# A change to a kernel

A Trainium2 kernel in raw Bass. Each change is traced through the code before it is run; then its result is given, and at the end why.

## The inputs

From the reference program:

~~~python
D_MODEL = 1024
BATCH = 1
SEQ = 1024
DEPTH = 1
CHUNK = 64
HEAD_DIM = 64
A_Q_HEADS = 8
A_KV_HEADS = 2
A_GROUP = A_Q_HEADS // A_KV_HEADS
A_WINDOW = 128
A_BAND = A_WINDOW // CHUNK
B_HEADS = 8
B_LEFT_CHUNKS = 8
B_BAND = B_LEFT_CHUNKS + 1
B_REL_CLIP = 256
T5_BUCKETS = 32
T5_MAX_DIST = 128
D_FF = 4 * D_MODEL
EPS = 1e-6
SCALE = HEAD_DIM ** -0.5
NEG = -1e30
A_Q_W = A_Q_HEADS * HEAD_DIM
A_KV_W = A_KV_HEADS * HEAD_DIM
B_W = B_HEADS * HEAD_DIM
MIX_W = A_Q_W + B_W
IN_W = A_Q_W + 2 * A_KV_W + 3 * B_W
kernel_name = "hybrid_swa_sink_chunked_relbias_block"
_drawn_inputs = setup_inputs
def setup_inputs(seed: int = 0) -> dict:
    key = jax.random.key(seed)
    ks = jax.random.split(key, 14)
    f32 = jnp.float32
    nrm = lambda k, shp, sc: jax.random.normal(k, shp, f32) * sc
    return {
        "x": nrm(ks[0], (BATCH, SEQ, D_MODEL), 1.0),
        "w_in": nrm(ks[1], (DEPTH, D_MODEL, IN_W), D_MODEL ** -0.5),
        "b_in": nrm(ks[2], (DEPTH, IN_W), 0.02),
        "w_out": nrm(ks[3], (DEPTH, MIX_W, D_MODEL), MIX_W ** -0.5),
        "sinks": nrm(ks[4], (DEPTH, A_Q_HEADS), 0.5),
        "t5_bias": nrm(ks[5], (T5_BUCKETS, A_Q_HEADS), 0.2),
        "rel_table": nrm(ks[6], (DEPTH, 2 * B_REL_CLIP + 1, B_HEADS), 0.2),
        "g_pre_mix": 1.0 + nrm(ks[7], (DEPTH, D_MODEL), 0.05),
        "g_post_mix": 1.0 + nrm(ks[8], (DEPTH, D_MODEL), 0.05),
        "g_pre_mlp": 1.0 + nrm(ks[9], (DEPTH, D_MODEL), 0.05),
        "g_post_mlp": 1.0 + nrm(ks[10], (DEPTH, D_MODEL), 0.05),
        "w_up": nrm(ks[11], (DEPTH, D_MODEL, D_FF), D_MODEL ** -0.5),
        "w_down": nrm(ks[12], (DEPTH, D_FF, D_MODEL), D_FF ** -0.5),
    }
def setup_inputs(seed=0):
    import zlib
    import numpy as np
    out = dict(_drawn_inputs(seed))
    spreads = {}
    factors = {'sinks': 8.0}
    for name, (base, spread) in spreads.items():
        noise = np.random.default_rng([zlib.crc32(name.encode()), seed]).standard_normal(out[name].shape)
        drawn = base * np.exp(spread * noise) if base else spread * noise
        out[name] = __import__('jax').numpy.asarray(drawn.astype(out[name].dtype))
    for name, factor in factors.items():
        out[name] = (out[name] * factor).astype(out[name].dtype)
    return out
~~~

## The kernel

This version passes the check below. Parts that the changes do not touch are left out, as marked.

~~~python
import math
from contextlib import ExitStack
import numpy as np
import concourse.bass as bass
from concourse import mybir
P = 128
D = 1024
SEQ = 1024
T = SEQ // P
KT = D // P
HD = 64
FF = 4 * D
# ... lines 13 to 17 left out
FC = 256
NCH = FF // FC
FIRST_TILES = 3
FILL_TILES = 10
VW = 640
VH = VW // 2
A_STEPS = 4 * T
STEPS = 8 * T
LATE_TILE = 2 * T - 2
V_HALVES = 2 * (T - 2)
HALVES = V_HALVES + 2 * FILL_TILES
LATE = 54
# ... lines 30 to 39 left out
HALF = SEQ // 2
KH = KT // 2
# ... lines 42 to 45 left out
MADE = {cp: n + 1 for n, cp in enumerate(SEQUENCE)}
# ... lines 47 to 59 left out
A_KEYS, B_KEYS = 2, 5
# ... lines 61 to 73 left out
PARTS = ((5, 4, 6), (5, 6, 7), (5, 7, 8), (6, 4, 6), (6, 6, 8), (7, 4, 8), (4, 4, 8), (3, 4, 8))
# ... lines 75 to 82 left out
def keys_of(n):
    return min(n % T + 1, B_KEYS)
def columns_of(n):
    return (64 if place(n)[1] == 0 else 0), 3 * 64
def paired(n):
    return A_STEPS + 2 <= n < PAIRED and n % T < 4
# ... lines 89 to 104 left out
    return done + 3
def chunks_of(n):
# ... lines 107 to 117 stand in the diff
KX = KT - len(EXCHANGED)
SPLIT_WITH = ((), (1,), (2,), (3, 4), (5,), (6,), (7,), ())
# ... lines 120 to 124 left out
def blocks_squared(k):
# ... lines 126 to 140 stand in the diff
    by_act = chunks_of(n)[c][2]
    return (0 if by_act else len(TURNED_A)) + sum(d[2] == by_act for m in range(n) for d in chunks_of(m)) + sum(d[2] == by_act for d in chunks_of(n)[:c + 1])
def copies(n, by_act):
    return (0 if by_act else len(TURNED_A)) + sum(c[2] == by_act for m in range(n + 1) for c in chunks_of(m))
CHUNK_BANKS = chunk_banks()
# ... lines 146 to 155 left out
def build(nc, x, w_in, b_in, w_out, sinks, t5, rel, g_pre_mix, g_post_mix, g_pre_mlp, g_post_mlp,
# ... lines 157 to 159 left out
    def sb(name, kb, shape, dt=F32):
        return nc.alloc_sbuf_tensor_at(name, shape, dt, offset=base + int(kb * 1024))
    def sem(name):
        return ctx.enter_context(nc.semaphore(name))
# ... lines 164 to 170 stand in the diff
        ak_lo = sb("ak_lo", 104, [P, SEQ], F32R)
        aq_hi, aq_lo = ([sb(f"{n}{s}", at + 4 * i, [P, SEQ], F32R) for s, at in enumerate((108, 184, 192, 138.25))]
                        for i, n in enumerate(("aq_hi", "aq_lo")))
        bias_b = sb("bias_b", 116, [P, 2, 2, B_KEYS * P])
        bias_a = [sb(f"bias_a{p // 2}", at, [P, 2, 2, 3 * 64])[:, p % 2]
                  for q, at in ((0, 122), (2, 129.0625)) for p in (q, q + 1)]
# ... lines 177 to 189 stand in the diff
        w1_raw = sb("w1_raw", 64, [P, KT, FIRST_TILES * P])
# ... lines 191 to 253 left out
        ident = sb("ident", 206.5, [P, P])
# ... lines 255 to 260 left out
        ss1, std1, var1, ya1, rs1 = (small[:, 42 + 8 * n:50 + 8 * n] for n in range(5))
        nmax, rsum, rinv = ([small[:, at + 4 * n:at + 4 * n + 4] for at in (82, 124)] for n in range(3))
# ... lines 263 to 266 left out
        ps = ctx.enter_context(nc.psum_tensor("ps", [P, 8, 512], F32))
# ... lines 268 to 276 left out
        def load_first_weights(eng, g):
            k0, k1 = ((0, 1), (1, 3), (3, KT))[g]
            eng.dma_start(w1_raw[:, k0:k1, 0:P], w_in[AK, :, k0:k1, :]).then_inc(s_w1[g], 16)
            for hh in range(2):
# ... lines 281 to 283 left out
                else:
                    for p in range(2):
                        at = P + P * p + 64 * hh
# ... lines 287 to 290 left out
        def blocks(ap):
            return ap.rearrange("p (k n) -> p k n", n=P)
# ... lines 293 to 301 left out
        def bias_of(e):
            at = (13, 1, 3, 2, 4)[e] if e < 5 else 5 + (e - 5) // 2 + 4 * is_key(e)
# ... lines 304 to 313 left out
        def score_of(n, hh):
            if n < A_STEPS:
                c0, c1 = columns_of(n)
                return ps[:, 2 * (n // 2 % 2) + hh, n % 2 * 256:n % 2 * 256 + c1 - c0]
            w = keys_of(n) * P
            off = 512 - w // 2 if w > 512 else 512 if paired(n) and n % 2 else 0
            return two(2 * hh)[:, off:off + w]
        def first_probs(r):
            return prob_a[r % 2 if r >= AHEAD else 0]
        def turn(r):
            return r % 2 if T <= r < 2 * T else 0
        def prob_of(n, hh):
            return prob_b[:, 2 * (n % 2) + hh]
        def prob_t(n, hh):
            return probT_b[:, 2 * (n % 2) + hh]
        def chunk_copy(n, c):
            first, count, by_act = chunks_of(n)[c]
            nk = keys_of(n)
# ... lines 332 to 347 stand in the diff
        vrow = nc.dram_tensor("value_bias_row", (5, P), F32).ap()
        x1_dram = nc.dram_tensor("x1_rows", (SEQ, D), F32).ap()
        h_dram = nc.dram_tensor("h2_row_tiles", (TURNED, P, D), F32).ap()
# ... lines 351 to 361 stand in the diff
        s_sc = sem("sink_columns_ready")
# ... lines 363 to 371 left out
        s_sq = sem("squares_ready")
# ... lines 373 to 380 stand in the diff
        s_v01 = sem("first_values_done")
        s_first = sem("first_halves_done")
        s_fill = sem("fill_halves_done")
        s_vst = sem("value_halves_stored")
# ... lines 385 to 393 left out
        s_nm = sem("negmax_ready")
# ... lines 395 to 400 stand in the diff
        s_pv = sem("pv_done")
        s_mix = sem("mix_stored")
# ... lines 403 to 507 left out
        def _(sp):
            def load_x(k):
                src = x[:, k * P:(k + 1) * P].rearrange("(t p) n -> p t n", p=P)
                if k:
                    sp.dma_start(xraw[:, k], src).then_inc(s_in[k], 16)
                else:
                    sp.dma_start(xraw[:, 0, 0:4], src[:, 0:4]).then_inc(s_in[0], 16)
                    sp.dma_start(g1, g_pre_mix).then_inc(s_g1, 16)
                    sp.dma_start(xraw[:, 0, 4:8], src[:, 4:8]).then_inc(s_x0, 16)
# ... lines 517 to 524 left out
            def load_bias(p):
                s = p % 2
                for hh in range(2):
                    if p < 4:
                        sp.dma_start(bias_a[p][:, hh],
                                     bass.AP(a_rep.tensor, (p + 4 * hh) * P * LA + P - 1 + 64, [[LA - 1, P], [1, 3 * 64]])
                                     ).then_inc(s_bl[s], 16)
                    else:
                        sp.dma_start(bias_b[:, s, hh],
                                     bass.AP(b_rep.tensor, (2 * (p - 4) + hh) * P * LB + P - 1, [[LB - 1, P], [1, B_KEYS * P]])
                                     ).then_inc(s_bl[s], 16)
            def load_fill(j):
                if j == 0:
                    sp.wait_ge(s_sq, blocks_squared(KT - 1))
                else:
                    sp.wait_ge(s_fill, V_HALVES + 2 * (j - 1))
                s = j % 2
                if j < 2:
                    p = j + 2
                    for hh in range(2):
                        sp.dma_start(w_raw[s][:, :, 64 * hh:64 * hh + 64],
                                     w_in[p // 2 + 2 * hh, :, :, 64 * (p % 2):64 * (p % 2) + 64]).then_inc(s_win[s], 16)
                else:
                    sp.dma_start(w_raw[s][:], w_in[(BQ, BK)[j % 2] + j // 2 - 1]).then_inc(s_win[s], 16)
            def replicate_bias(h):
                sp.dma_start(b_rep[h], bass.AP(bdram.tensor, h * (LA + LB) + LA, [[0, P], [1, LB]])).then_inc(s_rep, 16)
            def exchange_probs(r):
# ... lines 552 to 554 left out
                sp.wait_ge(s_p, 4 * r + 4)
                sp.dma_start(p_dram[m], first_probs(r).rearrange("p h n -> p (h n)")).then_inc(s_hst, 16)
                sp.wait_ge(s_hst, 48 + 16 * (m + 1))
                rows = p_dram[m].rearrange("(c j) (h a i) -> a j h c i", c=4, a=4, i=32)
# ... lines 559 to 564 stand in the diff
                else:
                    load_x(k)
# ... lines 567 to 580 left out
            sp.dma_start(bv[:], bass.AP(vrow.tensor, 0, [[0, P], [1, VW]])).then_inc(s_bv, 16)
            sp.wait_ge(s_rowst, 32)
            sp.dma_start(a_rep, bass.AP(bdram.tensor, 0, [[LA + LB, 8], [0, P], [1, LA]])).then_inc(s_rep, 16)
            load_fill(0)
            sp.wait_ge(s_rep, 16)
# ... lines 586 to 590 left out
            load_bias(2)
            load_bias(3)
            def shift_values(g):
                first, end = ((1, 3), (3, 6), (6, T))[g]
# ... lines 595 to 602 stand in the diff
                if r == 2:
                    shift_values(1)
# ... lines 605 to 607 left out
            load_fill(1)
# ... lines 609 to 615 left out
            sp.wait_ge(s_rep, 16 + 16 * 8)
# ... lines 617 to 619 left out
            load_fill(4)
            for r in range(10, 2 * T):
                exchange_probs(r)
            load_fill(5)
# ... lines 624 to 637 stand in the diff
                    sp.dma_start(wo_raw[0:64, k], w_out[64 * k:64 * k + 64, :]).then_inc(s_in[k], 16)
# ... lines 639 to 641 left out
            sp.wait_ge(s_et, 2 * (FIRST_TILES + FILL_TILES))
            sp.dma_start(gy[:], bass.AP(g_post_mix.tensor, 0, [[0, P], [1, D]])).then_inc(s_gy, 16)
            sp.dma_start(up_raw[0][:], w_up[0]).then_inc(s_up[0], 16)
            sp.wait_ge(s_pv, STEPS)
# ... lines 646 to 700 left out
            def load_down_weights(i):
# ... lines 702 to 707 left out
                src = (w_down[c, :, 1, 0:HALF], w_down[c, :, 0, HALF:D], w_down[c, :, 1, HALF:D])[kind]
# ... lines 709 to 867 left out
        def _(act):
# ... lines 869 to 885 left out
            def value_hi(k):
                act.wait_ge(s_vs[k], 16)
                nc.scalar.activation(wv_hi[k][:], wv_raw[k][:], ACT.Copy).then_inc(s_wvhi, 1)
            def first_hi(k):
                act.wait_ge(s_w1[(k >= 1) + (k >= 3)], 80 if k else 48)
                nc.scalar.activation(w1_hi[:, k], w1_raw[:, k], ACT.Copy).then_inc(s_w1hi, 1)
            act.wait_ge(s_g1, 16)
            for k in range(KT):
# ... lines 894 to 901 left out
                else:
# ... lines 903 to 905 left out
                    nc.scalar.activation(x_hi[:, k], column(k), ACT.Copy, scale=g1[:, k:k + 1]).then_inc(s_xhi, 1)
# ... lines 907 to 910 left out
                if k == KT - 1:
# ... lines 912 to 914 left out
                    nc.scalar.activation(std1, ss1, ACT.Sqrt, bias=epsc, scale=1.0 / D).then_inc(s_std1, 1)
# ... lines 916 to 918 left out
                    last.then_inc(s_rcol, 1)
            def tile_hi(i):
# ... lines 921 to 926 left out
                nc.scalar.activation(tile_buffers(e)[0][:, h * 512:h * 512 + 512], tmp[:, i % 2], ACT.Identity,
                                     bias=bias_of(e)).then_inc(s_ehi, 1)
            value_hi(4)
            act.wait_ge(s_rowp, 1)
            nc.scalar.activation(rrow[:], two(6), ACT.Copy).then_inc(s_row, 1)
# ... lines 932 to 934 left out
            for i in range(2 * FIRST_TILES):
# ... lines 936 to 942 stand in the diff
                nc.scalar.activation(dst, src, ACT.Copy).then_inc(s_pta, 1)
            def exp(n, hh):
# ... lines 945 to 958 stand in the diff
                both = rounds[0] // T == rounds[-1] // T
                for part in (rounds,) if both else ([r] for r in rounds):
                    p, t, at = 2 * (part[0] // T), part[0] % T, (part[0] + 1) % 2 * 256
                    last = nc.scalar.activation(
                        mix[:, 0, t:t + len(part), p:p + 2],
                        ps[:, 7, at:at + 256 * len(part)].rearrange("p (q k n) -> p q k n", q=len(part), k=2), ACT.Copy)
                last.then_inc(s_mix, 1)
# ... lines 966 to 972 stand in the diff
            def mix_hi(pos):
                nc.scalar.activation(blocks4(mixr_hi, pos), mix[:, :, ORDER[pos]], ACT.Copy).then_inc(s_mh, 1)
            def splits(n):
                for j in range(FILL_TILES):
                    if split_step(j) == n:
                        act.wait_ge(s_win[j % 2], 32 + 16 * (j // 2))
                        nc.scalar.activation(wf_hi[j % 2][:], w_raw[j % 2][:], ACT.Copy).then_inc(s_whi0, 1)
# ... lines 980 to 995 left out
            for n in range(2 * T, A_STEPS, 4):
# ... lines 997 to 1005 left out
                if chunks_of(n + 1):
# ... lines 1007 to 1010 left out
                splits(n + 3)
# ... lines 1012 to 1019 stand in the diff
                    tiles_hi(halves_done(n - 1))
                if n < STEPS and not (paired(n) and n % 2):
# ... lines 1022 to 1027 stand in the diff
                if paired(n) and n % 2:
                    for m in (n - 1, n):
                        if chunks_of(m)[0][2]:
                            copy_chunk(m, 0)
                if 1 <= n <= STEPS:
                    for c in range(0 if n >= LATE else 1, len(chunks_of(n - 1))):
# ... lines 1034 to 1041 left out
                if n == STEPS - 2:
                    act.wait_ge(s_mix, 16)
                    mix_hi(0)
            def group0_hi(pos):
# ... lines 1046 to 1055 left out
                nc.scalar.activation(b1_hi[:, :, j * P:(j + 1) * P], raw[:, j % 2], ACT.Copy).then_inc(s_b1hi, 1)
# ... lines 1057 to 1068 left out
            def b_hi_part(n):
                p, first, end = PARTS[n]
# ... lines 1071 to 1083 left out
            def w_hi(c, ps_):
                s = c % 2
                w = up_raw[s]
                for p in ps_:
                    if p in (1, 2, 4):
                        act.wait_ge(s_up[s], 16 * (c // 2 + 1))
                        src = {1: w[:, 0:KH, 0:P], 2: w[:, KH:KT, 0:P], 4: w[:, KH:KT, P:FC]}[p]
                    else:
                        act.wait_ge(s_wsum, sum_at(c, p))
                        src = wc_raw[s][p][:]
# ... lines 1094 to 1264 left out
        def _(dve):
# ... lines 1266 to 1281 left out
            for k in range(KT):
# ... lines 1283 to 1291 left out
                else:
# ... lines 1293 to 1300 left out
                    if k == KT - 1:
                        dve.wait_ge(s_ss1, len(EXCHANGED))
                        nc.vector.tensor_reduce(out=quarters[:], in_=parts[:].rearrange("p k c -> p c k"),
                                                axis=mybir.AxisListType.X, op=ALU.add).then_inc(s_ss1, 1)
# ... lines 1305 to 1314 left out
                elif k == KT - 1:
# ... lines 1316 to 1327 left out
                    last.then_inc(s_rcol, 1)
                    for n in range(5):
                        value_lo(n)
            def tile_scaled(i):
                e, h = half_tile(i)
                if i < 2 * FIRST_TILES:
                    dve.wait_ge(s_first, i + 1)
                    bank = 2 * e + h
                else:
                    dve.wait_ge(s_fill, V_HALVES + i - 2 * FIRST_TILES + 1)
                    bank = fill_bank(V_HALVES + i - 2 * FIRST_TILES)
# ... lines 1339 to 1343 left out
            def tile_lo(i):
# ... lines 1345 to 1352 left out
                nc.vector.scalar_tensor_tensor(out=lo[:, cols], in0=tmp[:, i % 2], scalar=bias_of(e),
# ... lines 1354 to 1361 stand in the diff
            dve.wait_ge(s_const, 192)
            nc.vector.tensor_scalar(bcol[:, 1:9], bcol[:, 1:9], -SCALE, None, ALU.mult).then_inc(s_bsc, 1)
            nc.vector.tensor_scalar(sink, sink, -1.0, None, ALU.mult).then_inc(s_sink, 1)
# ... lines 1365 to 1375 left out
            def scores_a(n):
                r = n // 2
                p, t = place(n)
                c0, c1 = columns_of(n)
# ... lines 1380 to 1383 left out
                elif n % 2 == 0:
                    dve.wait_ge(s_p, 2 * n if r < T else 4 * max(T, r - 1))
                for hh in range(2):
                    slot = 2 * (n % 2) + hh
                    if hh == 0:
                        dve.wait_ge(s_qk, n + (2 if n % 2 == 0 else 1))
                    at = 6 + 4 * turn(r) + slot
                    nc.vector.memset(spare[:, at:at + 1], 0.0)
                    nc.vector.tensor_tensor_reduce(
                        score_a[turn(r)][:, slot, c0:c1], score_of(n, hh), bias_a[p][:, hh, c0:c1], 1.0,
                        sink[:, p + 4 * hh:p + 4 * hh + 1], ALU.add, ALU.min, nmax[turn(r)][:, slot:slot + 1]
                        ).then_inc(s_nm, 1)
            def turn_a(r):
# ... lines 1397 to 1400 left out
                if r >= 2:
                    dve.wait_ge(s_pv, 2 * r - 2)
                nc.vector.transpose(probT_a[r % 2].rearrange("p h n -> p (h n)"),
                                    first_probs(r).rearrange("p h n -> p (h n)")).then_inc(s_ptd, 1)
            def normalize_a(n):
                r = n // 2
                dve.wait_ge(s_exp, 4 * r + 4)
                nc.vector.reciprocal(rinv[turn(r)], rsum[turn(r)]).then_inc(s_ri, 4)
# ... lines 1409 to 1411 left out
                elif former >= 0:
                    dve.wait_ge(s_pt, chunks_until(2 * former + 2))
                dve.wait_ge(s_ri, 4 * r + 4)
                prob = first_probs(r)
                score, scale = score_a[turn(r)], rinv[turn(r)].unsqueeze(2).to_broadcast([P, 4, P])
                if place(n)[1] == 0:
                    nc.vector.tensor_tensor(prob[:], score[:, :, 64:192], scale, ALU.mult).then_inc(s_p, 4)
                else:
                    nc.vector.tensor_tensor(prob[0:64], score[0:64, :, 0:P], scale[0:64], ALU.mult)
                    nc.vector.tensor_tensor(prob[64:P], score[64:P, :, 64:192], scale[64:P], ALU.mult).then_inc(s_p, 4)
            def scores(n):
                p, t = n // T, n % T
                c0 = first_column(n)
                c1 = B_KEYS * P
                if t == 0:
                    dve.wait_ge(s_bm, p + 1)
                if n == A_STEPS:
                    dve.wait_ge(s_p, 2 * A_STEPS)
                elif n > A_STEPS:
                    dve.wait_ge(s_pt, chunks_until(n - 1))
                for hh in range(2):
# ... lines 1433 to 1447 stand in the diff
                nc.vector.tensor_scalar(prob_of(n, hh)[:, c0:c1], prob_of(n, hh)[:, c0:c1], rinv[0][:, at:at + 1],
                                        None, ALU.mult).then_inc(s_p, 1)
            def copy_chunk(n, c):
                dve.wait_ge(s_pt, chunks_until(n) + c + 1)
                if n >= 2:
# ... lines 1453 to 1458 stand in the diff
                        copy_chunk(n, c)
# ... lines 1460 to 1523 left out
                splits(n + 3)
# ... lines 1525 to 1530 stand in the diff
                    take_low(done)
                if n >= LATE or n == A_STEPS + 2:
                    copies_of(n - 1)
                if paired(n) and n % T == 2:
                    scores(n + 1)
                if n < STEPS and not (paired(n) and n % 2):
                    for hh in range(2):
                        normalize(n, hh)
                if n < LATE and n != A_STEPS + 2 and not paired(n - 1):
                    copies_of(n - 1)
                if paired(n) and n % T == 0:
                    scores(n + 1)
                if paired(n) and n % 2 == 0:
                    for hh in range(2):
                        normalize(n + 1, hh)
                if paired(n) and n % 2:
# ... lines 1547 to 1601 left out
            def b_lo_part(n):
                p, first, end = PARTS[n]
# ... lines 1604 to 1612 left out
            def w_lo(c, ps_):
                s = c % 2
                w = up_raw[s]
                for p in ps_:
                    src = {1: w[:, 0:KH, 0:P], 2: w[:, KH:KT, 0:P], 4: w[:, KH:KT, P:FC]}[p] if p in (1, 2, 4) else wc_raw[s][p][:]
# ... lines 1618 to 1912 left out
        def _(pe):
# ... lines 1914 to 2018 left out
            def scores_a(n):
# ... lines 2020 to 2024 left out
                if n >= 4 and n % 2 == 0:
                    pe.wait_ge(s_nm, 2 * n - 4)
# ... lines 2027 to 2034 left out
            def transposes_a(n):
                if n // 2 in TURNED_A:
                    return
                bank, former = CHUNK_BANKS[n + 1, 0]
                if former is not None:
                    pe.wait_ge(s_pta, copied(*former))
                pe.wait_ge(s_p, 2 * n + 4)
                for hh in range(2):
                    for i in range(2):
                        at = (2 * hh + i) * P
                        last = pe.transpose(ps[:, bank, at:at + P], first_probs(n // 2)[:, 2 * i + hh], ident[:])
                last.then_inc(s_pt, 1)
            def weigh_a(n):
# ... lines 2048 to 2052 left out
                if r < T:
                    pe.wait_ge(s_vst, 2 * t + 2)
                    if t:
                        pe.wait_ge(s_tab, 32 if t < 3 else 64 if t < 6 else 96)
# ... lines 2057 to 2068 stand in the diff
                p, t = n // T, n % T
                nk = keys_of(n)
                first = (t + 1 - nk) * P
                if t == 0:
# ... lines 2073 to 2078 stand in the diff
                width = nk * P // parts
                for c in range(parts):
                    keys = slice(first + c * width, first + (c + 1) * width)
                    for i, (q, k) in enumerate(((qh, kh), (qh, kl), (ql, kh))):
                        for hh in range(2):
                            rows = slice(64 * hh, 64 * hh + 64)
# ... lines 2085 to 2087 left out
            def transposes(n, c):
                start, count, by_act = chunks_of(n)[c]
                nk = keys_of(n)
                bank, former = CHUNK_BANKS[n, c]
                c0 = first_column(n)
                if former is None:
                    if bank == 4:
# ... lines 2095 to 2106 stand in the diff
                nk = keys_of(n)
# ... lines 2108 to 2121 stand in the diff
                for blk in range(2):
                    pe.matmul(ps[:, blk, :], mixr_hi[:, 1, k], wo_hi[:, k, blk * 512:blk * 512 + 512],
                              start=(k == 0), stop=False)
            for n in range(0, A_STEPS, 4):
# ... lines 2126 to 2131 left out
                first, end = filled(n - 1), filled(n + 3)
                for m in range(first, end):
                    if n and m == first + 2:
                        transposes_a(n - 2)
                    if m == first + (14 if n < 12 else 7):
                        transposes_a(n)
# ... lines 2138 to 2146 stand in the diff
                    scores(n + 1)
                if n == A_STEPS:
                    weigh_a(n - 6)
                    weigh_a(n - 4)
                    for m in range(first, end):
# ... lines 2152 to 2155 left out
                if n == A_STEPS + 1:
                    weigh_a(n - 3)
                if paired(n) and n % 2:
                    for c in range(len(chunks_of(n - 1))):
                        transposes(n - 1, c)
# ... lines 2161 to 2179 stand in the diff
                    first_out(0)
                    first_out(1)
            first_out(2)
            weigh(STEPS - 1)
# ... lines 2184 to 2251 left out
            def product(c, p, between=None):
                s = c % 2
                pe.wait_ge(s_wlo[s], weights_at(c, p))
                at = MADE[c, p] - 1
# ... lines 2256 to 2382 left out
~~~

## The check

Each version is built for the chip and then run in the instruction-level simulator with its race detector on. The run must end, and the outputs must be finite and agree with the reference within bounds. A version can fail by a data race, a semaphore race, a deadlock, NaN or inf, wrong values, a read of memory that it has not written, or a refusal by the build. The simulator fills memory that was never written with NaN and refuses most reads of bytes that still belong to an earlier tile. The race detector takes semaphore waits and drains, with what follows from them, as order. Queue order serves between TensorE's matmuls and transposes, except in the row-tile case below; on another engine it does not order a compute instruction's write after an earlier compute instruction's read, whatever the distance. It also counts as data races, when nothing orders them, two engines on one PSUM bank and 32-partition quadrant, reads included; two matmuls from different row tiles of one tiling mode into one bank and quadrant; and two Pool instructions in which different Q7 cores both read or both write the same 16 partitions, the cores being counted from each operand's start partition. A wait on an engine's compute instruction covers its earlier compute instructions. Most reads of SBUF or PSUM bytes last written under another tensor's name are refused, padding included.

## Change 1, to the kernel above

~~~diff
--- before.py
+++ after.py
@@ -107,11 +107,25 @@
     nk = keys_of(n)
     if n < A_STEPS:
         return [(0, 4, True)] if n % 2 and n // 2 not in TURNED_A else []
-    if paired(n) and nk <= 2:
-        return [(0, 2 * nk, nk == 1)]
+    if turned_b(n):
+        return [(nk, nk, True)] if nk < B_KEYS else [(nk, 4, True), (nk + 4, 1, False)]
     if nk < B_KEYS:
         return [(0, nk, True), (nk, nk, False)]
     return [(0, 4, True), (4, 4, True), (8, 2, n >= LATE - 1)]
+TURNED_B = range(A_STEPS + 2, LATE - 2)
+def turned_b(n):
+    return n in TURNED_B
+def turns_until(n):
+    return min(max(n - TURNED_B[0], 0), len(TURNED_B))
+def weigh_bank(n):
+    return 5 if n // 4 in (9, 11) else 7
+def weighed_in(n):
+    if n < A_STEPS + 3 or n < LATE and n % 2 == 0:
+        return ()
+    if n < LATE:
+        return {A_STEPS + 3: (n - 3, n - 2), A_STEPS + 5: (n - 3,)}.get(n, (n - 4, n - 3))
+    return {LATE: (n - 3,), LATE + 1: (n - 3, n - 2)}.get(n, (n - 2,))
+MIX_STORES = {A_STEPS + 8: 8, A_STEPS + 12: 9, A_STEPS + 16: 10, A_STEPS + 20: 11, LATE + 1: 12, LATE + 4: 13, LATE + 8: 14, LATE + 12: 15}
 def fill_bank(m):
     return 4 + m % 2 if m < SINGLE else 4
 EXCHANGED = (4, 5, 6, 7)
@@ -126,15 +140,21 @@
     return rows_squared(k) + k - EXCHANGED[0] + 1
 def chunks_until(n):
     return sum(len(chunks_of(m)) for m in range(n))
+def chunk_column(n, c):
+    if not turned_b(n):
+        return 0
+    return P if n % T == 1 else 0
 def chunk_banks():
     banks, last = {}, {}
     for n in range(STEPS):
         for c in range(len(chunks_of(n))):
             if n >= LATE - 1:
                 bank = (6, 4, 5)[(len(banks) + A_STEPS // 2) % 3]
+            elif turned_b(n):
+                bank = 6
             else:
-                bank = 6 if n < A_STEPS else 5 if paired(n) and n % T == 1 else (6, 5, 6)[c]
-            banks[n, c] = bank, last.get(bank)
+                bank = 6 if n < A_STEPS else (6, 5, 6)[c]
+            banks[n, c] = bank, last.get(bank) if chunk_column(n, c) != P else None
             last[bank] = n, c
     return banks
 def copied(n, c):
@@ -164,7 +184,7 @@
     with ctx:
         x_hi = sb("x_hi", 0, [P, KT, SEQ], F32R)
         x_lo = sb("x_lo", 32, [P, KT, SEQ], F32R)
-        v_tok = sb("v_tok", 64, [P, T, VW])
+        v_tok = sb("v_tok", 64, [P, VW // 64, T, 64])
         q_hi, q_lo, k_hi, k_lo = ([sb(f"{n}{s}", 84 + 16 * s + 4 * i, [P, SEQ], F32R) for s in range(2)]
                                   for i, n in enumerate(("bq_hi", "bq_lo", "bk_hi", "bk_lo")))
         ak_hi = sb("ak_hi", 100, [P, SEQ], F32R)
@@ -177,13 +197,14 @@
         score_a = [sb(f"score_a{n}", at, [P, 4, 3 * 64 + 1]) for n, at in enumerate((126.03125, 122))]
         prob_a = [sb(f"prob_a{n}", at, [P, 4, P]) for n, at in enumerate((132.0625, 204))]
         probT_a = [sb(f"probT_a{n}", at, [P, 4, P]) for n, at in enumerate((134.0625, 136.0625))]
-        v_odd = (sb("v_odd0", 125.03125, [P, 2, P]), sb("v_odd1", 166.25, [P, 3, P]), sb("v_odd2", 121, [P, 2, P]))
+        v_odd = (sb("v_odd0", 125.03125, [P, 2, 2, 64]), sb("v_odd1", 166.25, [P, 2, 3, 64]), sb("v_odd2", 121, [P, 2, 2, 64]))
         prob_b = sb("prob_b", 126.0625, [P, 4, B_KEYS * P])
         probT_b = sb("probT_b", 136.0625, [P, 4, B_KEYS * P])
         tmp = sb("tmp", 146.25, [P, 2, 512])
         w_raw, wf_lo, wf_hi = ([sb(f"{n}{s}", 150.25 + 8 * s + at, [P, KT, P], dt) for s in range(2)]
                                for n, at, dt in (("w_raw", 0, F32), ("wf_lo", 0, F32R), ("wf_hi", 4, F32R)))
         mix = sb("mix", 168, [P, 2, T, 4, P])
+        turn_in = [sb(f"turn_in{n}", at, [P, B_KEYS * P]) for n, at in enumerate((64, 204))]
         rrow = sb("rrow", 200, [P, SEQ])
         bv = sb("bv", 204, [P, VW])
         xraw = sb("xraw", 168, [P, KX, T, P])
@@ -332,16 +353,33 @@
             if n < A_STEPS:
                 return probT_a[n // 2 % 2].rearrange("p h n -> p (h n)"), ps[:, CHUNK_BANKS[n, c][0], :]
             heads = probT_b[:, 2 * (n % 2):2 * (n % 2) + 2]
-            out = ps[:, CHUNK_BANKS[n, c][0], 0:count * P]
+            at = chunk_column(n, c)
+            out = ps[:, CHUNK_BANKS[n, c][0], at:at + count * P]
+            if turned_b(n):
+                return heads[:, 1, first % nk * P:(first % nk + count) * P], out
             if nk == B_KEYS:
                 return heads.rearrange("p h n -> p (h n)")[:, first * P:(first + count) * P], out
             nh = count // nk
             return heads[:, first // nk:first // nk + nh, 0:nk * P], out.rearrange("p (h n) -> p h n", h=nh)
         def odd_values(t):
             g = (t >= 3) + (t >= 6)
-            return v_odd[g][:, t - (1, 3, 6)[g]]
+            return v_odd[g][:, :, t - (1, 3, 6)[g]]
         def first_column(n):
             return (B_KEYS - keys_of(n)) * P
+        def exchanged(n):
+            return s_pld[n % 2], pld0[n % 2] + 64 * (-(-turns_until(n + 1) // 2))
+        def sent_probs(n):
+            return prob_of(n, 0)[:, 0:keys_of(n) * P]
+        def quarters_first(ap):
+            return ap.rearrange("p (a k i) -> p k a i", a=4, i=32)
+        def key_blocks(ap):
+            return ap.rearrange("p (k a i) -> p k a i", a=4, i=32)
+        def weighed_probs(n, hh, k):
+            if hh == 0 and turned_b(n):
+                return prob_t(n, hh)[:, 0:keys_of(n) * P].rearrange("p (c k j) -> p k c j", c=4, j=32)[:, k]
+            return prob_t(n, hh)[:, k * P:(k + 1) * P]
+        def probs_made(n, hh):
+            return 2 * n + hh + 1 - turns_until(n + 1)
         bdram = nc.dram_tensor("bias_rows", (8, LA + LB), F32).ap()
         a_rep = nc.dram_tensor("bias_a_rep", (8, P, LA), F32).ap()
         b_rep = nc.dram_tensor("bias_b_rep", (8, P, LB), F32).ap()
@@ -351,11 +389,11 @@
         p_dram = nc.dram_tensor("prob_round_tiles", (len(TURNED_A), P, 4 * P), F32).ap()
         s_const = sem("const_landed")
         s_g1 = sem("g1_landed")
-        s_tab = sem("value_halves_landed")
+        s_tab = sem("value_halves_landed_then_even_probs_exchanged")
         s_rows = sem("bias_rows_ready")
         s_rowst = sem("bias_rows_stored")
         s_bv = sem("value_biases_turned_stored_then_landed")
-        s_rep = sem("bias_rows_replicated")
+        s_rep = sem("bias_rows_replicated_then_odd_probs_exchanged")
         s_id = sem("ones_ident_cleared_then_sel_ready")
         s_bsc = sem("query_biases_scaled")
         s_sink = sem("sink_ready")
@@ -373,8 +411,8 @@
         s_ss1 = sem("block_squares_reduced_parts_added_quarters_added_then_sumsq_ready")
         s_std1 = sem("std1_ready")
         s_ch1 = sem("rstd1_step")
-        s_rcol = sem("rstd_columns_ready")
-        s_rowp = sem("rstd_rows_ready")
+        s_rcol = sem("rstd_columns_ready_then_probs_turned")
+        s_rowp = sem("rstd_rows_then_exchanged_probs_ready")
         s_row = sem("rstd_rows_copied")
         s_wvhi = sem("value_weights_hi_ready")
         s_wvlo = sem("value_weights_lo_ready")
@@ -395,6 +433,9 @@
         s_exp = sem("exp_ready")
         s_ri = sem("rowsum_inverted")
         s_p = sem("probs_ready")
+        s_pb, pb0 = s_rowp, 1
+        s_tb, tb0 = s_rcol, 2
+        s_pld, pld0 = (s_tab, s_rep), (96, 144)
         s_pt = sem("probs_transposed")
         s_pta = sem("probsT_by_act")
         s_ptd = sem("probsT_by_dve")
@@ -559,6 +600,18 @@
                 for a in range(4):
                     sp.dma_start(first_probs(r)[32 * a:32 * a + 32].rearrange("j h (c i) -> j h c i", c=4), rows[a]
                                  ).then_inc(s_hb[m % 2], 16)
+            def exchange_step(n):
+                if not turned_b(n):
+                    return
+                m = keys_of(n) * 32
+                sp.wait_ge(s_pb, pb0 + turns_until(n + 1))
+                if n < TURNED_B[2]:
+                    sp.wait_ge(s_pv, A_STEPS)
+                else:
+                    sp.wait_ge(s_tb, tb0 + turns_until(n - 1))
+                for a in range(4):
+                    sp.dma_start(turn_in[n % 2][32 * a:32 * a + 32, 0:4 * m].rearrange("j (c m) -> j c m", c=4),
+                                 sent_probs(n)[:, a * m:a * m + m]).then_inc(s_pld[n % 2], 16)
             for k in range(KT):
                 if k in EXCHANGED:
                     load_x_blocks(k)
@@ -595,8 +648,8 @@
                 sp.wait_ge(s_vst, 2 * end - 1)
                 if g:
                     sp.wait_ge(s_tab, 32 * g)
-                sp.dma_start(v_odd[g][0:64], v_tok[64:P, first - 1:end - 1, 0:P]).then_inc(s_tab, 16)
-                sp.dma_start(v_odd[g][64:P], v_tok[0:64, first:end, 0:P]).then_inc(s_tab, 16)
+                sp.dma_start(v_odd[g][0:64], v_tok[64:P, 0:2, first - 1:end - 1]).then_inc(s_tab, 16)
+                sp.dma_start(v_odd[g][64:P], v_tok[0:64, 0:2, first:end]).then_inc(s_tab, 16)
             shift_values(0)
             for r in range(4):
                 exchange_probs(r)
@@ -624,14 +677,13 @@
             sp.wait_ge(s_nm, 8 * T)
             sp.wait_ge(s_pv, A_STEPS)
             load_bias(5)
-            load_fill(6)
-            load_fill(7)
-            sp.wait_ge(s_nm, 10 * T)
-            load_bias(6)
-            load_fill(8)
-            load_fill(9)
-            sp.wait_ge(s_nm, 12 * T)
-            load_bias(7)
+            for n in range(A_STEPS + 1, LATE):
+                exchange_step(n)
+                if n % T == T - 1:
+                    sp.wait_ge(s_nm, 2 * n + 2)
+                    load_bias(n // T + 2)
+                elif n % 4 == 1 and n // 4 - 2 < FILL_TILES:
+                    load_fill(n // 4 - 2)
             sp.wait_ge(s_fill, HALVES)
             for k in range(KT):
                 if k < 4:
@@ -936,7 +988,7 @@
                 tile_hi(i)
             nc.scalar.activation(spare[:, 3:4], epsc, ACT.Exp)
             def copy_chunk(n, c):
-                act.wait_ge(s_pt, chunks_until(n) + c + 1)
+                act.wait_ge(s_pt, chunks_until(n) + c + (2 if turned_b(n) and n % T == 0 else 1))
                 if n >= 4:
                     act.wait_ge(s_pv, n - 3 if n < A_STEPS else n - 1)
                 dst, src = chunk_copy(n, c)
@@ -945,14 +997,22 @@
                 act.wait_ge(s_nm, 2 * n + hh + 1)
                 slot = 2 * (n % 2) + hh
                 if n < A_STEPS:
-                    buf, c0 = score_a[turn(n // 2)], columns_of(n)[0]
+                    src = dst = score_a[turn(n // 2)][:, slot, columns_of(n)[0]:]
                     act.wait_ge(s_sc, n // 2 + 1)
-                else:
-                    buf, c0 = prob_b, first_column(n)
+                elif hh == 0 and turned_b(n):
+                    src, dst = key_blocks(score_of(n, 0)), quarters_first(sent_probs(n))
+                    if turned_b(n - 2):
+                        act.wait_ge(*exchanged(n - 2))
+                else:
+                    src = dst = prob_of(n, hh)[:, first_column(n):]
                 if n >= 2:
                     act.wait_ge(s_ri, 2 * (n - 2) + hh + 1)
-                nc.scalar.activation(buf[:, slot, c0:], buf[:, slot, c0:], ACT.Exp, bias=nmax[turn(n // 2)][:, slot:slot + 1],
+                nc.scalar.activation(dst, src, ACT.Exp, bias=nmax[turn(n // 2)][:, slot:slot + 1],
                                      scale=-1.0, accum_out=rsum[turn(n // 2)][:, slot:slot + 1]).then_inc(s_exp, 1)
+            def normalize(n):
+                at = 2 * (n % 2)
+                act.wait_ge(s_ri, 2 * n + 1)
+                nc.scalar.activation(sent_probs(n), sent_probs(n), ACT.Copy, scale=rinv[0][:, at:at + 1]).then_inc(s_pb, 1)
             def store_first_mix(n):
                 rounds = [r for r in (n // 2 - 3, n // 2 - 2) if 0 <= r < 2 * T]
                 act.wait_ge(s_pv, 2 * rounds[-1] + 2)
@@ -966,7 +1026,8 @@
             def store_mix(g):
                 act.wait_ge(s_pv, 4 * g + 4)
                 t = 4 * (g % 2)
-                nc.scalar.activation(mix[:, 1, t:t + 4, g // 2 - 4], blocks(ps[:, 7, :]), ACT.Copy).then_inc(s_mix, 1)
+                nc.scalar.activation(mix[:, 1, t:t + 4, g // 2 - 4], blocks(ps[:, weigh_bank(4 * g), :]), ACT.Copy
+                                     ).then_inc(s_mix, 1)
             def wo_high(k):
                 act.wait_ge(s_in[k], (64 if k in EXCHANGED else 16) + (32 if k < 4 else 16))
                 nc.scalar.activation(wo_hi[:, k], wo_raw[:, k], ACT.Copy).then_inc(s_wohi, 1)
@@ -1012,8 +1073,8 @@
             for n in range(A_STEPS, STEPS + 3):
                 if n == A_STEPS + 2:
                     store_first_mix(n + 2)
-                elif n % 4 == 2:
-                    store_mix((n - 6) // 4)
+                elif n in MIX_STORES:
+                    store_mix(MIX_STORES[n])
                 if A_STEPS < n < LATE and not paired(n - 1):
                     copy_chunk(n - 1, 0)
                 if n == LATE:
@@ -1022,6 +1083,8 @@
                     for m in (n, n + 1) if paired(n) else (n,):
                         for hh in range(2):
                             exp(m, hh)
+                        if turned_b(m):
+                            normalize(m)
                 if n == A_STEPS:
                     copy_chunk(n - 1, 0)
                     store_first_mix(n)
@@ -1354,8 +1417,10 @@
                                                in1=hi[:, cols].bitcast(F32), op0=ALU.add, op1=ALU.subtract).then_inc(s_elo, 1)
             def values(t, b, bank):
                 cols = slice(b * VH, b * VH + VH)
-                nc.vector.scalar_tensor_tensor(out=v_tok[:, t, cols], in0=ps[:, bank, 0:VH], scalar=rs1[:, t:t + 1],
-                                               in1=bv[:, cols], op0=ALU.mult, op1=ALU.add).then_inc(s_vst, 1)
+                units = VH // 64
+                nc.vector.scalar_tensor_tensor(out=v_tok[:, b * units:b * units + units, t],
+                                               in0=ps[:, bank, 0:VH].rearrange("p (u n) -> p u n", n=64), scalar=rs1[:, t:t + 1],
+                                               in1=bv[:, cols].rearrange("p (u n) -> p u n", n=64), op0=ALU.mult, op1=ALU.add).then_inc(s_vst, 1)
             dve.wait_ge(s_row, 1)
             tile_scaled(0)
             tile_scaled(1)
@@ -1433,15 +1498,22 @@
                     slot = 2 * (n % 2) + hh
                     if hh == 0:
                         dve.wait_ge(s_qk, n + 1)
+                        if turned_b(n - 2) and not turned_b(n):
+                            dve.wait_ge(*exchanged(n - 2))
                     nc.vector.memset(spare[:, 4 * (n % 2) + hh:4 * (n % 2) + hh + 1], 0.0)
                     nc.vector.tensor_tensor_reduce(
-                        prob_b[:, slot, c0:c1], score_of(n, hh), bias_b[:, p % 2, hh, c0:c1], 1.0, 3.0e38, ALU.add, ALU.min,
+                        score_of(n, hh) if hh == 0 and turned_b(n) else prob_of(n, hh)[:, c0:c1], score_of(n, hh), bias_b[:, p % 2, hh, c0:c1], 1.0, 3.0e38, ALU.add, ALU.min,
                         nmax[0][:, slot:slot + 1]).then_inc(s_nm, 1)
             def normalize(n, hh):
                 at = 2 * (n % 2) + hh
                 dve.wait_ge(s_exp, 2 * n + hh + 1)
-                dve.wait_ge(s_p, 2 * (n - 2) + hh + 1)
+                if hh == 0 and turned_b(n - 2):
+                    dve.wait_ge(s_pb, pb0 + turns_until(n - 1))
+                else:
+                    dve.wait_ge(s_p, 2 * (n - 2) + hh + 1 if n < A_STEPS + 2 else probs_made(n - 2, hh))
                 nc.vector.reciprocal(rinv[0][:, at:at + 1], rsum[0][:, at:at + 1]).then_inc(s_ri, 1)
+                if hh == 0 and turned_b(n):
+                    return
                 c0 = first_column(n)
                 c1 = B_KEYS * P
                 dve.wait_ge(s_ri, 2 * n + hh + 1)
@@ -1453,6 +1525,11 @@
                     dve.wait_ge(s_pv, n - 1)
                 dst, src = chunk_copy(n, c)
                 nc.vector.tensor_copy(dst, src).then_inc(s_ptd, 1)
+            def turn_probs(n):
+                dve.wait_ge(*exchanged(n))
+                dve.wait_ge(s_pv, n - 1)
+                cols = slice(0, keys_of(n) * P)
+                nc.vector.transpose(prob_t(n, 0)[:, cols], turn_in[n % 2][:, cols]).then_inc(s_tb, 1)
             def copies_of(n):
                 for c in range(len(chunks_of(n))):
                     if not chunks_of(n)[c][2]:
@@ -1525,6 +1602,8 @@
             for n in range(A_STEPS, STEPS + 1):
                 done = halves_done(n - 1)
                 take(done)
+                if turned_b(n - 2):
+                    turn_probs(n - 2)
                 if n < STEPS and not (paired(n) and n % 2):
                     scores(n)
                 if n == LATE:
@@ -2057,12 +2136,12 @@
                 if r % 2:
                     pe.wait_ge(s_mix, (r + 1) // 2)
                 for half in range(2):
-                    values = odd_values(t) if t and half == 0 else v_tok[:, t]
                     for hh in range(2):
                         heads = slice(hh, 4, 2) if r in TURNED_A else slice(2 * hh, 2 * hh + 2)
                         cols = slice(64 * hh, 64 * hh + 64)
+                        values = odd_values(t)[:, hh] if t and half == 0 else v_tok[:, hh, t]
                         out_ = ps[cols, 7, :].rearrange("p (q i n) -> p q i n", q=2, i=2)[:, (r + 1) % 2, :, 64 * half:64 * half + 64]
-                        last = pe.matmul(out_, values[:, cols], probT_a[r % 2][:, heads, 64 * half:64 * half + 64],
+                        last = pe.matmul(out_, values, probT_a[r % 2][:, heads, 64 * half:64 * half + 64],
                                          start=True, stop=True)
                 last.then_inc(s_pv, 2)
             def scores(n):
@@ -2073,6 +2152,8 @@
                     pe.wait_ge(s_elo, (14, 18, 22, 26)[p - 4])
                 if not (paired(n) and n % 2):
                     pe.wait_ge(s_nm, 2 * n)
+                    if turned_b(n - 1):
+                        pe.wait_ge(s_exp, 2 * n - 1)
                 qh, ql, kh, kl = pair_operands(n)
                 tok = slice(t * P, (t + 1) * P)
                 parts = 2 if nk * P > 512 else 1
@@ -2095,12 +2176,15 @@
                         pe.wait_ge(s_et, 2 * (FIRST_TILES + FILL_TILES))
                     elif bank == 5:
                         pe.wait_ge(s_et, scaled_when(SINGLE - 2))
+                elif (n, c) == (TURNED_B[-1] + 1, 1):
+                    pe.wait_ge(s_mix, 13)
                 else:
                     pe.wait_ge(s_pta if chunks_of(former[0])[former[1]][2] else s_ptd, copied(*former))
-                pe.wait_ge(s_p, 2 * n + (start + count - 1) // nk + 1)
+                pe.wait_ge(s_p, probs_made(n, (start + count - 1) // nk))
                 for i in range(count):
                     hh, k = (start + i) // nk, (start + i) % nk
-                    last = pe.transpose(ps[:, bank, i * P:(i + 1) * P], prob_of(n, hh)[:, c0 + k * P:c0 + (k + 1) * P], ident[:])
+                    at = chunk_column(n, c) + i * P
+                    last = pe.transpose(ps[:, bank, at:at + P], prob_of(n, hh)[:, c0 + k * P:c0 + (k + 1) * P], ident[:])
                 last.then_inc(s_pt, 1)
             def weigh(n):
                 p, t = n // T, n % T
@@ -2108,14 +2192,17 @@
                 pe.wait_ge(s_pta, copies(n, True))
                 if copies(n, False):
                     pe.wait_ge(s_ptd, copies(n, False))
+                if turned_b(n):
+                    pe.wait_ge(s_tb, tb0 + turns_until(n + 1))
                 if n % 4 == 0:
-                    pe.wait_ge(s_mix, n // 4 + 1)
-                at = P + P * (p - 4)
+                    pe.wait_ge(s_mix, n // 4 + (n // 4 in (8, 13, 14, 15)))
                 for k in range(nk):
                     for hh in range(2):
-                        last = pe.matmul(ps[64 * hh:64 * hh + 64, 7, (t % 4) * P:(t % 4) * P + P],
-                                         v_tok[:, t + 1 - nk + k, at + 64 * hh:at + 64 * hh + 64],
-                                         prob_t(n, hh)[:, k * P:(k + 1) * P], start=(k == 0), stop=(k == nk - 1))
+                        out_ = ps[64 * hh:64 * hh + 64, weigh_bank(n), (t % 4) * P:(t % 4) * P + P]
+                        if hh == 0 and turned_b(n):
+                            out_ = out_.rearrange("p (j c) -> p c j", c=4)
+                        last = pe.matmul(out_, v_tok[:, 2 + 2 * (p - 4) + hh, t + 1 - nk + k],
+                                         weighed_probs(n, hh, k), start=(k == 0), stop=(k == nk - 1))
                 last.then_inc(s_pv, 1)
             def first_out(k):
                 pe.wait_ge(s_wohi, k + 1)
@@ -2138,9 +2225,9 @@
                     fill(m)
             for n in range(A_STEPS, STEPS + 1):
                 first, end = min(filled(n - 1), 8 * HALVES), filled(min(n, STEPS - 1))
-                if A_STEPS + 2 < n < LATE and n % 2:
-                    weigh(n - 3)
-                    weigh(n - 2)
+                if n < LATE:
+                    for m in weighed_in(n):
+                        weigh(m)
                 if n < STEPS and not (paired(n) and n % 2):
                     scores(n)
                 if paired(n) and n % 2 == 0:
@@ -2161,19 +2248,19 @@
                     if n % T == 1:
                         transposes(n, 0)
                 elif not paired(n - 1):
-                    transposes(n - 1, 0)
-                    transposes(n - 1, 1)
+                    for c in range(1 if turned_b(n - 1) else 2):
+                        transposes(n - 1, c)
                 for m in range(first, end):
-                    if m == first + 2 and n % T == 3:
+                    if m == first + 3 and n % T == 3:
                         transposes(n, 0)
-                        transposes(n, 1)
-                    elif m == first + 2 and len(chunks_of(n - 1)) == 3:
-                        transposes(n - 1, 2)
+                    elif m == first + 2 and keys_of(n - 1) == B_KEYS:
+                        transposes(n - 1, len(chunks_of(n - 1)) - 1)
                     fill(m)
                 if first + 2 >= end and len(chunks_of(n - 1)) == 3:
                     transposes(n - 1, 2)
                 if n >= LATE:
-                    weigh(n - 2)
+                    for m in weighed_in(n):
+                        weigh(m)
                 if n == STEPS - 1:
                     pe.wait_ge(s_nm, 2 * STEPS)
                     pe.wait_ge(s_mh, 1)
~~~

### Trace

1. Hunks in order.
   - `chunks_of`: turned steps send only head 1 through PE. New: `TURNED_B`, `weigh_bank`, `weighed_in`, `MIX_STORES`.
   - `chunk_banks`: turned chunks all go to bank 6, with column 128 for `n % T == 1`.
   - SBUF: `v_tok` and `v_odd` reordered; `turn_in` added at 64 and 204 KiB.
   - Helpers and semaphores: `s_tab`, `s_rep`, `s_rowp` and `s_rcol` reused.
   - SP: `exchange_step`, loads interleaved.
   - ACT: `exp` from PSUM for head 0, `normalize`, mix stores rescheduled.
   - DVE: scores written back to PSUM, `turn_probs`.
   - PE: `weigh_a` and `weigh` operands, waits on `s_exp` and `s_mix`, order of `weigh` and `transposes`.

2. Constants: T=8, A_STEPS=32, STEPS=64, LATE=54, `TURNED_B` = 34..51. Key counts: 34 has 3, 35 has 4, 36..39 have 5, 40 has 1, 41 has 2.

3. Space. `v_tok` stays 10*8*64*4 = 20480 bytes, 64..84. `turn_in0` takes 2560 bytes at 64, over units 0 and 1, which only the A heads read. `turn_in1` takes 204..206.5, ending where `ident` starts, over `bv` and `prob_a1`. Steps 34 and 35 wait `s_pv` >= 32, which follows all of `weigh_a`. That closes both overlaps, and B reads `v_tok` units from 2 up.

4. Is the layout right? The exp writes columns (a k i). Quarter `a` moves to partitions 32a+j, columns (c, k, i), with query 4j+c. A 32x32 transpose gives partition 32a+i, columns (c k j). `weighed_probs` reads [k, c, j], and the output view `"p (j c) -> p c j"` puts it at query 4j+c. The values agree. The DMA pairs [32,4,m] with [128,m]: equal element counts, unequal shapes; whether the builder takes that is not printed.

5. Semaphore bases. `s_tab` ends at 3*32 = 96 and `s_rep` at 16+128 = 144, matching `pld0`. Each exchange adds 64. Exchange n+2 waits `s_tb` for turn n, which waited for exchange n in full, so no partial counts mix. `s_rcol` has two earlier increments, matching `tb0`=2. `probs_made(34,1)` = 70-1 = 69: 64 from A, 4 from 32 and 33, one from 34. Correct.

6. Score banks. ACT now reads head 0 scores from PSUM. The next PE score, unless it is the second of a pair, waits `s_exp` >= 2n-1, that is, exp(n-1,0). In a pair, n and n+1 use different banks. DVE follows PE through `s_qk`. Closed.

7. Mix counts. A makes 9 stores, group 8 is the tenth. `weigh(36)` in bank 5 waits 9, `weigh(40)` in bank 7 waits 10 (group 8), 44 waits 11, 48 waits 12, 52 waits 14. Each matches the former user of its bank. `transposes(52,1)` in bank 5 waits 13, group 11's store. Closed.

8. Bank 6, steps 40 and 41. Columns 0..127 and 128..383 are disjoint, and ACT's copy of 40 waits for one further `s_pt`, the transposes of 41. No bank conflict there.

9. The new schedule of `weigh`. By `weighed_in`: n=35 gives (32,33), n=37 gives (34,), n=39 gives (35,36), n=41 gives (37,38), and so on to 53 with (49,50), 54 with (51,), 55 with (52,53). Every step is weighed once. The old code at n=37 ran `weigh(34)` and `weigh(35)`; now 35 moves to n=39. Does anything between need `weigh(35)`?

10. ACT's copy: `act.wait_ge(s_pv, n-3 if n < A_STEPS else n - 1)`. `s_pv` is 32 after A and each `weigh(n)` brings it to n+1. `copy_chunk(36,0)` needs 35, which is `weigh(34)`, run at the head of PE iteration 37. Fine. `copy_chunk(37,0)` needs 36, which is `weigh(35)`, run at the head of PE iteration 39. The wait itself is needed: probT slot 1 still holds step 35.

11. What does PE need before iteration 39? `chunks_of(37)` is `[(5, 4, True), (9, 1, False)]`, both in bank 6. In `chunk_banks`, (37,0) sets `last[6]`, and (37,1) has `chunk_column` 0, so its former is (37,0). PE iteration 38 issues `transposes(37,0)` and then, at `m == first + 2` with `keys_of(37) == B_KEYS`, `transposes(37,1)`. The latter runs `pe.wait_ge(s_pta ..., copied(37,0))`, since chunk (37,0) is copied by ACT.

12. The cycle: PE in iteration 38 waits for ACT's copy of (37,0). ACT in iteration 38 (`copy_chunk(n - 1, 0)`, as 37 is not paired) waits `s_pv` >= 36. Only `weigh(35)` brings `s_pv` there, and PE reaches it in iteration 39, after the blocked transpose. `s_pv` stands at 35. PE's queue keeps matmuls in program order, by the Trainium skill's page on the TensorEngine, so `weigh(35)` cannot pass.

13. Could another line break it? Omitted lines might hold a `weigh`, but the printed schedule already covers all of 32..63 once, and a second call would upset `s_pv`. If iteration 38 had fewer than three fill pieces, `transposes(37,1)` would not be issued at all: the fallback asks for three chunks and step 37 has two. Then `transposes(38, 0)` would wait on a DVE copy of a chunk never transposed, which also hangs. The other exchanges give no escape.

14. Would something fail sooner? `turn_probs(34)` at DVE iteration 36 needs `s_pv` 33, already met by `weigh(32)` at 35. SP's `load_fill(6)` stands before exchange 34 and needs `s_fill` 22; the length of the fill schedule is in lines left out. If it fell short, that too would be a hang. Steps 39, 45 and 47 repeat the fault of 37.

15. Weighing: the cycle of step 12 is certain on every schedule, formed by printed waits. The unequal DMA shapes are only a possible build refusal. The forecast is a deadlock around step 37, found by the simulator stopping with PE, ACT, then DVE and SP all waiting.

Verdict before the run: it deadlocks (chance of passing: 5 in 100).

### Result

The version deadlocked.

~~~text
DeadlockException: Deadlock detected!
simulate(): machine quiescent with 6 timeline(s) still parked — deadlock:
  Core 0: ACT waits for PE, PE waits for ACT.
  Core 0: ACT is stuck at I-2469 (Activation, kernel.py:995): pv_done (Sem167) is 35 and must be >= 36. PE I-8577 (Matmult, kernel.py:2204) would add 1, but comes 16 instructions after I-8559, where PE is stuck; 28 more instructions would add to it.
  Core 0: PE is stuck at I-8559 (EventSemaphore, just before kernel.py:2187): probsT_by_act (Sem165) is 10 and must be >= 11. ACT I-2469 (Activation, kernel.py:995) would add 1, but ACT is stuck at it; 41 more instructions would add to it.
  Core 0: SP is stuck at I-556 (EventSemaphore, just before kernel.py:613): rstd_rows_then_exchanged_probs_ready (Sem141) is 5 and must be >= 6. ACT I-2478 (Activation, kernel.py:1015) would add 1, but comes 5 instructions after I-2469, where ACT is stuck; 13 more instructions would add to it.
  Core 0: PL is stuck at I-1612 (EventSemaphore, just before kernel.py:870): bias_landed0 (Sem156) is 96 and must be >= 128. SP I-568 (DMACopy, kernel.py:574) would add 16, but comes 10 instructions after I-556, where SP is stuck; 1 more instruction would add to it.
  Core 0: DVE is stuck at I-4665 (EventSemaphore, just before kernel.py:1514): exp_ready (Sem161) is 76 and must be >= 77. ACT I-2473 (Activation, kernel.py:1010) would add 1, but comes 2 instructions after I-2469, where ACT is stuck; 51 more instructions would add to it.
~~~

## Trying a fix

Step 12 found this cycle. PE I-8559 is `transposes(37, 1)`, wanting the eleventh `s_pta`; ACT I-2469 is `copy_chunk(37, 0)`, wanting `s_pv` 36. `weigh(35)` must precede that transpose; likewise 37, 43 and 45 for steps 39, 45 and 47, so odd steps move one iteration earlier.

~~~diff
--- before.py
+++ after.py
@@ -121,8 +121,8 @@
     return 5 if n // 4 in (9, 11) else 7
 def weighed_in(n):
-    if n < A_STEPS + 3 or n < LATE and n % 2 == 0:
+    if n < A_STEPS + 3 or n == A_STEPS + 4:
         return ()
     if n < LATE:
-        return {A_STEPS + 3: (n - 3, n - 2), A_STEPS + 5: (n - 3,)}.get(n, (n - 4, n - 3))
+        return (n - 3, n - 2) if n == A_STEPS + 3 else (n - 3,)
     return {LATE: (n - 3,), LATE + 1: (n - 3, n - 2)}.get(n, (n - 2,))
 MIX_STORES = {A_STEPS + 8: 8, A_STEPS + 12: 9, A_STEPS + 16: 10, A_STEPS + 20: 11, LATE + 1: 12, LATE + 4: 13, LATE + 8: 14, LATE + 12: 15}
~~~

Iteration 38 now starts with `weigh(35)`, whose copy and turn precede it, so `s_pv` reaches 36 before `transposes(37, 1)`. Steps 32..53 are still weighed once, in order; every even step keeps its iteration and its `s_mix` count. `weigh(39)` at 42 needs only the turn at DVE iteration 41. The remaining risk is later: unprinted fill and split schedules, and races behind iteration 38 that the deadlock hid. Chance of passing: 77 in 100.

The patched version passed the check.

The run confirms that no wait cycle is left at step 37, nor at 39, 45 or 47, and that no race or wrong value lay behind it; the patched version was not run on a chip. It cures the fault with no added wait, giving up the pairing of weighings at odd iterations 39 to 53. Two corrections: "needs only the turn" omits `weigh(39)`'s `s_pta` and `s_ptd` copy waits. "odd steps move one iteration earlier" holds for 35..49; 33, 51 and 53 stay.

## Why change 1 failed

The deciding rule comes from the code, and the message agrees: an increment that stands, in an in-order queue, behind a wait that depends on it never comes. Before the change, iteration 37 ran both `weigh(n - 3)` and `weigh(n - 2)`, so `weigh(35)` stood ahead of every transpose of step 37.

A chip would hang too: the Trainium skill, "TensorE: Matmul & The Clock Gate", keeps matmuls in program order, and an unsatisfiable wait is a hang (not run).

The trace in hindsight. The forecast before the first run was right, by the real cause. Steps 9 to 12 decided it.

Step 7 is false in one place: "Each matches the former user of its bank". For `weigh(36)` the wait of 9 covers only the A stores; bank 5's last user before it was chunk (33, 1), not a mix store.

Step 4's doubt about unequal DMA shapes is settled: the kernel was built, and SP had gone on to exchange 38. Step 14's doubt is settled too, since SP passed `load_fill(6)`. Step 13's branch with fewer than three fill pieces rested on left-out lines and was not needed; PE blocked on an ACT copy. In that branch, with fewer pieces, `transposes(37, 1)` would not be issued in iteration 38, and the hang would take another form. The repeats at 39, 45 and 47 follow from the code. The failing version stopped before them, and the patched version mends them together with step 37, so no run showed them alone.

To carry over. When a change delays the instructions that raise a progress semaphore, list each consumer's threshold by iteration and check that the in-order producer reaches it before any wait of its own that needs the consumer to have passed it. Here, two chunks of one step sharing a bank made PE depend on an ACT copy inside the delay.
